# A change to a kernel

A Trainium2 kernel in Tile. Each change is traced through the code before it is run; then its result is given, and at the end why.

## The inputs

From the reference program:

~~~python
D_MODEL = 1024
BATCH = 1
SEQ = 2048
DEPTH = 1
DEC_BATCH = 8
DEC_SEQ = 16
PAST_LEN = 1024
CHUNK = 64
D_SSM = D_MODEL // 2
SSM_CH = 16
SSM_GROUPS = D_SSM // SSM_CH
SSM_STATE = 64
D_ATTN = D_MODEL - D_SSM
HEAD_DIM = 64
N_HEADS = D_ATTN // HEAD_DIM
PAST_CHUNKS = 8
BAND = PAST_CHUNKS + 1
REL_CLIP = 128
N_REL = 2 * REL_CLIP + 1
EPS = 1e-6
NEG_INF = -1e30
DT_MIN = 1e-3
DT_MAX = 1e-1
SPLITS = [D_SSM, 2 * D_SSM, 2 * D_SSM + D_ATTN, 2 * D_SSM + 2 * D_ATTN, 2 * D_SSM + 3 * D_ATTN]
D_IN = 2 * D_SSM + 4 * D_ATTN
kernel_name = "hymba_s5_chunkband_stream_step"
_drawn_inputs = setup_inputs
def setup_inputs(seed: int = 0) -> dict:
    key = jax.random.key(seed)
    ks = jax.random.split(key, 24)
    f32 = jnp.float32
    kv_rows = min(PAST_CHUNKS * CHUNK, PAST_LEN)
    nrm = lambda k, shp: jax.random.normal(k, shp, f32)
    a_im_base = math.pi * jnp.arange(SSM_STATE, dtype=f32)
    return {
        "x_prompt": nrm(ks[0], (BATCH, SEQ, D_MODEL)),
        "x_sample": nrm(ks[1], (DEC_BATCH, DEC_SEQ, D_MODEL)),
        "cache_k": nrm(ks[2], (DEPTH, DEC_BATCH, kv_rows, N_HEADS, HEAD_DIM)),
        "cache_v": nrm(ks[3], (DEPTH, DEC_BATCH, kv_rows, N_HEADS, HEAD_DIM)),
        "state_ssm_re": 0.1 * nrm(ks[4], (DEPTH, DEC_BATCH, SSM_GROUPS, SSM_STATE)),
        "state_ssm_im": 0.1 * nrm(ks[5], (DEPTH, DEC_BATCH, SSM_GROUPS, SSM_STATE)),
        "norm_gain": 1.0 + 0.05 * nrm(ks[6], (DEPTH, D_MODEL)),
        "w_in": nrm(ks[7], (DEPTH, D_MODEL, D_IN)) * D_MODEL ** -0.5,
        "ssm_a_re": -0.5 + 0.01 * nrm(ks[8], (DEPTH, SSM_GROUPS, SSM_STATE)),
        "ssm_a_im": a_im_base + 0.01 * nrm(ks[9], (DEPTH, SSM_GROUPS, SSM_STATE)),
        "ssm_b_re": nrm(ks[10], (DEPTH, SSM_GROUPS, SSM_STATE, SSM_CH)) * (2 * SSM_CH) ** -0.5,
        "ssm_b_im": nrm(ks[11], (DEPTH, SSM_GROUPS, SSM_STATE, SSM_CH)) * (2 * SSM_CH) ** -0.5,
        "ssm_c_re": nrm(ks[12], (DEPTH, SSM_GROUPS, SSM_CH, SSM_STATE)) * SSM_STATE ** -0.5,
        "ssm_c_im": nrm(ks[13], (DEPTH, SSM_GROUPS, SSM_CH, SSM_STATE)) * SSM_STATE ** -0.5,
        "ssm_d": nrm(ks[14], (DEPTH, SSM_GROUPS, SSM_CH)),
        "ssm_log_dt": jax.random.uniform(ks[15], (DEPTH, SSM_GROUPS), f32, math.log(DT_MIN), math.log(DT_MAX)),
        "w_glu": nrm(ks[16], (DEPTH, D_SSM, 2 * D_SSM)) * D_SSM ** -0.5,
        "q_norm_gain": 1.0 + 0.05 * nrm(ks[17], (DEPTH, HEAD_DIM)),
        "k_norm_gain": 1.0 + 0.05 * nrm(ks[18], (DEPTH, HEAD_DIM)),
        "rel_bias": 0.1 * nrm(ks[19], (DEPTH, N_HEADS, N_REL)),
        "w_out": nrm(ks[20], (DEPTH, D_MODEL, D_MODEL)) * D_MODEL ** -0.5,
    }
def setup_inputs(seed=0):
    import zlib
    import numpy as np
    out = dict(_drawn_inputs(seed))
    spreads = {}
    factors = {'ssm_a_re': 3.896,
     'ssm_c_re': 4.059,
     'ssm_c_im': 3.899,
     'q_norm_gain': 8.0,
     'rel_bias': 8.0}
    for name, (base, spread) in spreads.items():
        noise = np.random.default_rng([zlib.crc32(name.encode()), seed]).standard_normal(out[name].shape)
        drawn = base * np.exp(spread * noise) if base else spread * noise
        out[name] = __import__('jax').numpy.asarray(drawn.astype(out[name].dtype))
    for name, factor in factors.items():
        out[name] = (out[name] * factor).astype(out[name].dtype)
    return out
~~~

## The kernel

This version passes the check below. Parts that the changes do not touch are left out, as marked.

~~~python
import math
from contextlib import ExitStack
import concourse.bass as bass
import concourse.tile as tile
from concourse import mybir
F32 = mybir.dt.float32
F32R = mybir.dt.float32r
I32 = mybir.dt.int32
AF = mybir.ActivationFunctionType
OP = mybir.AluOpType
AX = mybir.AxisListType
PSUM = bass.MemoryType.PSUM
DRAM = bass.MemoryType.DRAM
NT = 17
TILES = [16] + list(range(16))
NG, CH, NS = 32, 16, 64
L = 8
NCP = 256
NCS = 16
NB = 8
NH, HD = 8, 64
EPS = 1e-6
GB = 4
MAGIC = 12582912.0
MAGIC12 = 3072.0
BIG = 1e30
def fv(ap):
    return ap.bitcast(F32)
def ap_of(t, offset, pat):
    return bass.AP(tensor=t.tensor, offset=t.offset + offset, ap=pat)
class Build:
    def __init__(self, tc, I, O):
        self.tc, self.nc, self.I, self.O = tc, tc.nc, I, O
        self.flags = {}
        self.stacks = []
    def pool(self, st, name, bufs=1, side="left", space=None):
        kw = {"name": name, "bufs": bufs}
        if space is not None:
            kw["space"] = space
        if space is not DRAM:
            kw["side"] = side
        return st.enter_context(self.tc.tile_pool(**kw))
    def consts(self, st):
        nc, I = self.nc, self.I
        c = self.c = self.pool(st, "const")
        self.psm = self.pool(st, "psm", bufs=2, space=PSUM)
        self.pst = self.pool(st, "pst", bufs=1, space=PSUM)
        d = self.pool(st, "dram", space=DRAM)
        self.u_d = d.tile([NT * 128, 512], F32, name="u_d")
        self.y_d = d.tile([4, CH, 8, NT, 128], F32, name="y_d")
        self.kt_d = d.tile([4, 2, 64, 2, 2048], F32, name="kt_d")
        self.qt_d = d.tile([4, 2, 4, 64, 1024], F32, name="qt_d")
        self.vp_d = d.tile([2048, NH, 2, 64], F32, name="vp_d")
        self.vs_d = d.tile([128, 512], F32, name="vs_d")
        self.ga_d = d.tile([NT * 128, 512], F32, name="ga_d")
        self.gs_d = d.tile([NT * 128, 512], F32, name="gs_d")
        self.mt_d = d.tile([NT, 128, 8, 128], F32, name="mt_d")
        self.ms_d = d.tile([128, 512], F32, name="ms_d")
        self.rl_d = d.tile([NH, 768], F32, name="rl_d")
        self.tl_d = d.tile([NH, 128, 767], F32, name="tl_d")
        ip = c.tile([128, 128], I32, name="ip")
        nc.gpsimd.iota(ip, pattern=[[1, 128]], base=0, channel_multiplier=-1)
        self.ident = c.tile([128, 128], F32, name="ident")
        nc.vector.tensor_scalar(self.ident, ip, 0.0, None, op0=OP.is_equal)
        self.big = ip.bitcast(F32)[0:64, 0:64]
        nc.vector.memset(self.big, BIG)
        self.nhalf = c.tile([128, 8], F32, name="nhalf")
        nc.vector.memset(self.nhalf, -0.5)
        self.gain = c.tile([128, 8], F32, name="gain")
        nc.scalar.dma_start(self.gain, I["norm_gain"])
        self.kg2 = c.tile([128, 1], F32, name="kg2")
        self.qg2 = c.tile([128, 1], F32, name="qg2")
        self.kgrow = c.tile([128, 64], F32, name="kgrow")
        self.ss = c.tile([128, NT], F32, name="ss")
        self.rstd = c.tile([128, NT], F32, name="rstd")
        self.hrstd = c.tile([128, NT], F32, name="hrstd")
        self.ksd = d.tile([128, 4, 128], F32, name="ksd")
        self.qsd = d.tile([128, 4, 128], F32, name="qsd")
    def late_consts(self):
        nc, I = self.nc, self.I
        for s in range(2):
            nc.gpsimd.dma_start(self.kg2[64 * s:64 * s + 64], I["k_norm_gain"].rearrange("o d -> d o"))
            nc.gpsimd.dma_start(self.qg2[64 * s:64 * s + 64], I["q_norm_gain"].rearrange("o d -> d o"))
        nc.gpsimd.dma_start(self.kgrow, ap_of(I["k_norm_gain"], 0, [[0, 128], [1, 64]]))
        self.bias_line()
    PASSES = [("u", "k"), ("v", "q"), ("ga", "gs")]
    NAMES = ["u", "gs", "q", "k", "v", "ga"]
    NR = 5
    def open_fg(self, st):
# ... lines 90 to 92 left out
        I = self.I
        self.chunks = []
        for ps in range(3):
# ... lines 96 to 111 left out
    def load_w(self, n):
        if n < len(self.chunks):
            raw = self.wp.tile([128, 512], F32, tag="wraw", name="wraw", bufs=self.NR)
            self.nc.sync.dma_start(raw, self.chunks[n][1])
            self.raws[n] = raw
    def conv_w(self):
# ... lines 118 to 122 left out
        hi = self.wp.tile([128, 512], F32R, tag="whi", name="whi", bufs=16)
        lo = self.wp.tile([128, 512], F32R, tag="wlo", name="wlo", bufs=16)
# ... lines 125 to 142 left out
    def due(self, start, gap, n):
        self.cq += [start + gap * j for j in range(n)]
    def tick(self):
        self.step += 1
        while self.cq and self.step >= self.cq[0]:
            self.cq.pop(0)
            self.conv_w()
        while self.later and self.later[0][0] <= self.step:
            self.later.pop(0)[2]()
    def defer(self, n, fn):
        self.nd += 1
        self.later.append((self.step + n, self.nd, fn))
        self.later.sort(key=lambda e: e[:2])
    def use_spare(self):
        while self.spare:
            self.spare.pop(0)()
    def mm3(self, z, a, b, w, first, last):
        whi, wlo = w
        mm = self.nc.tensor.matmul
        mm(z, a, whi, start=first, stop=False)
        mm(z, a, wlo, start=False, stop=False)
        mm(z, b, whi, start=False, stop=last)
    def inproj(self):
        nc, I, tc = self.nc, self.I, self.tc
# ... lines 167 to 170 left out
        XR = {}
        def load_tok(t):
            xt = ev.tile([128, 1024], F32, tag="vhl", name="xtok", bufs=1)
            nc.sync.dma_start(xt, x3[t])
            return xt
        def dma_h(i):
            if i >= len(seq):
                return
            ps, t = seq[i]
            raw = hp.tile([128, 8, 128], F32, tag="xraw", name="xraw", bufs=1)
            nc.sync.dma_start(raw, I["xT"][t])
            XR[i] = raw, load_tok(t) if ps == 0 else None
        def sumsq(t, xt):
            nc.scalar.activation(out=xt, in_=xt, func=AF.Square, accum_out=self.ss[:, t:t + 1])
            r = self.rstd[:, t:t + 1]
            nc.gpsimd.tensor_scalar(r, self.ss[:, t:t + 1], 1.0 / 1024, EPS, op0=OP.mult, op1=OP.add)
            nc.gpsimd.tensor_tensor(out=r, in0=r, in1=self.nhalf[:, 0:1], op=OP.pow)
            nc.gpsimd.tensor_scalar(self.hrstd[:, t:t + 1], r, 0.5, None, op0=OP.mult)
        def conv_h(i):
            raw = XR[i][0]
            hi = hp.tile([128, 8, 128], F32R, tag="hhi", name="hhi")
            lo = hp.tile([128, 8, 128], F32R, tag="hlo", name="hlo")
            nc.scalar.activation(out=hi, in_=raw, func=AF.Copy)
            def rest():
                nc.vector.tensor_sub(lo, raw, fv(hi))
                xt = XR.pop(i)[1]
                if xt is not None:
                    sumsq(seq[i][1], xt)
                dma_h(i + 1)
            self.defer(2, rest)
            return hi, lo
        def rows(t):
            return slice(t * 128, (t + 1) * 128)
        def store(n, dst, src):
            self.defer(n, lambda: nc.sync.dma_start(dst, src))
        def ev_plain(g, t, z):
            r = self.rstd[:, t:t + 1]
            if g == "v" and t < 16:
                w = ev.tile([128, NH, 2, 64], F32R, tag="vhl", name="vhl", bufs=1)
# ... lines 210 to 216 left out
            o = ev.tile([128, 512], F32, tag="plain", name="plain")
# ... lines 218 to 227 left out
        def ev_norm(g, t, z):
            r = self.rstd[:, t:t + 1]
            zs = ev.tile([128, 512], F32, tag="zs", name="zs")
            sq = ev.tile([128, 512], F32, tag="sq", name="sq", bufs=1)
            s8 = ev.tile([128, 8], F32, tag="s8", name="s8")
# ... lines 233 to 235 left out
            def power():
                nc.vector.tensor_reduce(s8, sq.rearrange("p (h d) -> p h d", h=8), axis=AX.X, op=OP.add)
                nc.gpsimd.tensor_scalar(s8, s8, 1.0 / 64, EPS, op0=OP.mult, op1=OP.add)
                nc.gpsimd.tensor_tensor(out=s8, in0=s8, in1=self.nhalf, op=OP.pow)
            def scale():
                nc.vector.tensor_mul(z3, z3, s8[:, :, None].to_broadcast([128, 8, 64]))
                if g == "k" and t >= 12:
                    o = ev.tile([128, 512], F32, tag="plain", name="plain")
                    nc.gpsimd.tensor_tensor(out=o.rearrange("p (h d) -> p h d", h=8), in0=z3,
                                            in1=self.kgrow[:, None, :].to_broadcast([128, 8, 64]), op=OP.mult)
                    store(4, self.O["kp"][(t - 12) * 128:(t - 11) * 128] if t < 16 else self.O["ks"], o)
            def turn():
                pt = self.pst.tile([128, 4, 128], F32, tag="tr", name="pt")
# ... lines 249 to 251 left out
                o = ev.tile([128, 4, 2, 128], F32R, tag="kt", name="kt", bufs=1)
# ... lines 253 to 271 left out
        def ev_silu(g, t, z):
            th = ev.tile([128, 512], F32, tag="zs", name="th")
            xs = ev.tile([128, 512], F32, tag="sq", name="xs", bufs=1)
            o = ev.tile([128, 512], F32, tag="plain", name="plain")
# ... lines 276 to 279 left out
            def put():
                nc.sync.dma_start(self.ga_d[rows(t)] if g == "ga" else
                                  self.gs_d[rows(t)].rearrange("(j c) e -> c j e", j=L), o)
                self.flags[g, t] = True
            self.defer(4, put)
        EV = {"u": ev_plain, "v": ev_plain, "k": ev_norm, "q": ev_norm, "ga": ev_silu, "gs": ev_silu}
        x0 = ExitStack()
        p0 = self.pool(x0, "x0")
        raw = [p0.tile([128, 8, 128], F32, name=f"raw{j}") for j in range(2)]
        tok = [p0.tile([128, 1024], F32, name=f"tok{j}") for j in range(2)]
        H0 = [[hp.tile([128, 8, 128], F32R, tag=f"h{x}", name=f"h{x}") for x in ("hi", "lo")] for _ in range(2)]
        def quarter(j, q):
            c = slice(2 * q, 2 * q + 2)
            hi, lo = H0[j]
            nc.scalar.activation(out=hi[:, c], in_=raw[j][:, c], func=AF.Copy)
            nc.vector.tensor_sub(lo[:, c], raw[j][:, c], fv(hi[:, c]))
# ... lines 296 to 302 left out
        warm = self.pst.tile([128, 4, 128], F32, tag="tr", name="warm")
# ... lines 304 to 311 left out
        z0 = [self.psm.tile([128, 512], F32, tag="mm", name="z"),
              self.pst.tile([128, 4, 128], F32, tag="tr", name="z0").rearrange("p a b -> p (a b)")]
# ... lines 314 to 326 left out
        for j in range(2):
            z = self.psm.tile([128, 512], F32, tag="mm", name="z")
# ... lines 329 to 336 left out
        for ps in range(3):
            for ti, t in enumerate(TILES):
# ... lines 339 to 343 left out
                for gi in range(2):
                    g = passes[ps][gi]
                    z = self.psm.tile([128, 512], F32, tag="mm", name="z")
# ... lines 347 to 365 left out
    def exp_dve(self, pool, out, x, w):
        nc = self.nc
        ts, stt = nc.vector.tensor_scalar, nc.vector.scalar_tensor_tensor
        k = pool.tile([128, w], F32, tag="ek", name="ek")
        r = pool.tile([128, w], F32, tag="er", name="er")
        p = pool.tile([128, w], F32, tag="ep", name="ep")
        ki = pool.tile([128, w], I32, tag="eki", name="eki")
# ... lines 373 to 390 left out
        stt(out, p, 1.0, fv(ki), op0=OP.add, op1=OP.mult)
        yield self.C_PREP
    def s5(self):
        nc, I, tc = self.nc, self.I, self.tc
# ... lines 395 to 398 left out
        ps = self.pool(st, "s5ps", side="right", space=PSUM)
        def sgn_tile(name, top, bot):
            a = cp.tile([128, 1], F32, name=name)
            nc.vector.memset(a[0:64], top)
            nc.vector.memset(a[64:128], bot)
            return a
        sgp = sgn_tile("sgp", 1.0, -1.0)
        sgm = sgn_tile("sgm", -1.0, 1.0)
        X = cp.tile([128, NG, CH], F32, name="X")
        Xs = cp.tile([128, NG, CH], F32, name="Xs")
        PB = cp.tile([128, 1280], F32, name="PB")
# ... lines 410 to 412 left out
        ArD = cp.tile([128, NG, 9], F32, name="ArD")
        AiD = cp.tile([128, NG, 9], F32, name="AiD")
        ArS = cp.tile([128, NG, 9], F32, name="ArS")
        AiS = cp.tile([128, NG, 9], F32, name="AiS")
        cb = cp.tile([128, NG, 32], F32, name="cb")
        sb = cp.tile([128, NG, 32], F32, name="sb")
        AH0 = cp.tile([128, NG, NB], F32, name="AH0")
        AH0s = cp.tile([128, NG, NB], F32, name="AH0s")
        rho = cp.tile([128, NG], F32, name="rho")
        FINp = cp.tile([128, NG], F32, name="FINp")
        FINs = cp.tile([128, NB, NG], F32, name="FINs")
        Deye = cp.tile([16, NG, CH], F32, name="Deye")
        pst = ExitStack()
        pp = self.pool(pst, "s5p", side="right")
        PA = pp.tile([128, 1376], F32, name="PA")
# ... lines 428 to 435 left out
        def tiny(name, w=NG):
            return pp.tile([128, w], F32, name=name)
        are, aim, ldt = PA[:, 0:32], PA[:, 32:64], PA[:, 64:96]
# ... lines 439 to 444 left out
        tt(lr, dt, are, op=OP.mult)
# ... lines 446 to 448 left out
        def r12(v):
            m, e = math.frexp(v)
            return math.ldexp(round(m * 4096), e - 12)
# ... lines 452 to 454 left out
        lhr = pp.tile([128, NG], F32R, name="lhr")
# ... lines 456 to 474 left out
        E = 41
        NV = tiny("NV", E)
# ... lines 477 to 480 left out
        f = pp.tile(sh, F32, name="f")
        g = pp.tile(sh, F32, name="g")
        r = pp.tile(sh, F32, name="r")
# ... lines 484 to 506 left out
        MG = pp.tile([128, NG, 9], F32, name="MG")
# ... lines 508 to 527 left out
        tt(den, are, are, op=OP.mult)
# ... lines 529 to 533 left out
        tt(fr, nr, are, op=OP.mult)
# ... lines 535 to 539 left out
        tt(fi, A1i, are, op=OP.mult)
# ... lines 541 to 547 left out
        T1 = pp.tile(shc, F32, name="T1")
# ... lines 549 to 561 left out
        T2 = pp.tile(shb, F32, name="T2")
# ... lines 563 to 575 left out
        for i in range(2):
            t = cp2 = mp.tile([128, GB, 128], F32, name=f"T{i}", bufs=1)
# ... lines 578 to 581 left out
        NBATCH = NG // GB
        def build_a(b):
            gs = slice(b * GB, (b + 1) * GB)
            sha = [128, GB, 9, CH]
            ca = mp.tile(sha, F32, tag="CA", name="CA", bufs=3)
            tmp = mp.tile(sha, F32, tag="btmp", name="btmp", bufs=1)
# ... lines 588 to 592 left out
            vb = mp.tile(shv, F32, tag="bt", name="VBp", bufs=1)
            tmp2 = mp.tile(sha, F32, tag="btmp", name="btmp", bufs=1)
# ... lines 595 to 599 left out
        def build_b(b):
            gs = slice(b * GB, (b + 1) * GB)
            pv = ps.tile([128, GB, 128], F32, tag="ut", name="pv")
            for g in range(GB):
                nc.tensor.transpose(pv[:, g], VBp[b][:, g].rearrange("p j h -> p (j h)"), self.ident)
            vb = mp.tile([128, GB, 128], F32, tag="VB", name="VB")
            nc.scalar.activation(out=vb, in_=pv, func=AF.Copy)
            VB[b] = vb
        def build_c(b):
            pk = ps.tile([128, 128], F32, tag="ut", name="pk")
            for g in range(GB):
                nc.tensor.matmul(pk[32 * g:32 * g + 16], X[:, b * GB + g, :],
                                 CA[b][:, g, 0:8].rearrange("p j h -> p (j h)"), start=True, stop=True,
                                 tile_position=(0, 32 * g))
            KR[b] = pk
        def build_d(b):
            pk = KR[b]
            kr = KR[b] = mp.tile([16, GB, 128], F32, tag="bt", name="kr", bufs=1)
            for g in range(GB):
                nc.scalar.activation(out=kr[:, g], in_=pk[32 * g:32 * g + 16], func=AF.Copy)
            nc.vector.tensor_tensor(out=kr[:, :, 0:16], in0=kr[:, :, 0:16], in1=Deye[:, b * GB:(b + 1) * GB], op=OP.add)
        def build_e(b):
            kr = KR.pop(b)
            for j in range(8):
                nc.sync.dma_start(Tm[b % 2][16 * j:16 * j + 16, :, 16 * j:128], kr[:, :, 0:128 - 16 * j])
        u4 = self.u_d.rearrange("(c j) e -> c j e", j=L)
        BLK = [(0, 128), (128, 128), (256, 16)]
        COL = [16, 144, 0]
        U, P, UT, HP = {}, {}, {}, {}
        def load_u(b, i):
            c0, n = BLK[i]
            u = mp.tile([128, L, GB * CH], F32, tag="U", name="U", bufs=3)
            nc.sync.dma_start(u[0:n], u4[c0:c0 + n, :, b * GB * CH:(b + 1) * GB * CH])
            U[b, i] = u
        def perm_u(b, i):
            n = BLK[i][1]
            u = U.pop((b, i))
            o = mp.tile([128, GB, L, CH], F32, tag="P", name="P")
            src = u[0:n].rearrange("p j (g h) -> p g j h", g=GB)
            nc.scalar.activation(out=o[0:n], in_=src, func=AF.Copy)
            P[b, i] = o.rearrange("p g j h -> p g (j h)")
        def step_a(b, i):
            c0, n = BLK[i]
            if i == 0:
                UT[b] = mp.tile([128, GB, 272], F32, tag="UT", name="UT")
                HP[b] = mp.tile([128, GB, 273], F32, tag="HP", name="HP")
# ... lines 646 to 648 left out
            p = ps.tile([128, GB, 128], F32, tag="ut", name="ut")
# ... lines 650 to 653 left out
        def feed(n):
            def blk(m):
                return m // 3, m % 3
            if n + 3 < 3 * NBATCH:
                load_u(*blk(n + 3))
            if n + 1 < 3 * NBATCH:
                perm_u(*blk(n + 1))
            if n < 3 * NBATCH:
                step_a(*blk(n))
        def tables(q):
            sh = [128, 16, 16]
            co = mp.tile(sh, F32, tag="cos", name="cos", bufs=4)
            si = mp.tile(sh, F32, tag="sin", name="sin", bufs=4)
            tmp = mp.tile(sh, F32, tag="ttmp", name="ttmp", bufs=1)
            def bb(x):
                return x[:, q, None, 0:16].to_broadcast(sh)
            def aa(x):
                return x[:, q, 16:32, None].to_broadcast(sh)
# ... lines 672 to 675 left out
            tmp = mp.tile(sh, F32, tag="ttmp", name="ttmp", bufs=1)
# ... lines 677 to 681 left out
        VV, TB, GG, SV = {}, {}, {}, {}
        def step_b1(b, g):
            v = ps.tile([128, 272], F32, tag="v", name="v", bufs=2)
            nc.tensor.matmul(v, VB[b][:, g], UT[b][:, g], start=True, stop=True)
            VV[b, g] = v
        def step_swap(b, g):
            v = VV[b, g]
            vs = mp.tile([128, 256], F32, tag="vs", name="vs")
            nc.scalar.activation(out=vs[0:64], in_=v[64:128, 16:272], func=AF.Copy)
            nc.scalar.activation(out=vs[64:128], in_=v[0:64, 16:272], func=AF.Copy)
            if g == 0:
                SV[b] = mp.tile([128, GB, 2 * NB], F32, tag="sv", name="sv")
            nc.scalar.activation(out=SV[b][:, g], in_=v[:, 0:16], func=AF.Copy)
            VV[b, g] = v, vs
        def step_rot(b, g):
            q = b * GB + g
            v, vs = VV.pop((b, g))
            co, si = TB.pop(q)
            t1 = mp.tile([128, 256], F32, tag="t1", name="t1", bufs=1)
            t2 = mp.tile([128, 256], F32, tag="t2", name="t2", bufs=1)
            G = mp.tile([128, 256], F32, tag="G", name="G")
            tt(t1, co, v[:, 16:272], op=OP.mult)
            tt(t2, si, vs, op=OP.mult)
            tt(t1, t1, t2, op=OP.add)
            nc.vector.tensor_tensor_scan(G, rho[:, q:q + 1].to_broadcast([128, 256]), t1, 0.0, op0=OP.mult, op1=OP.add)
            GG[b, g] = G, co, si
        def step_gs(b, g):
            G, co, si = GG[b, g]
            Gs = mp.tile([128, 256], F32, tag="Gs", name="Gs", bufs=1)
            nc.scalar.activation(out=Gs[0:64], in_=G[64:128], func=AF.Copy)
            nc.scalar.activation(out=Gs[64:128], in_=G[0:64], func=AF.Copy)
            GG[b, g] = G, Gs, co, si
        def step_h(b, g):
            q = b * GB + g
            G, Gs, co, si = GG.pop((b, g))
            t3 = mp.tile([128, 256], F32, tag="t1", name="t1", bufs=1)
            t4 = mp.tile([128, 256], F32, tag="t2", name="t2", bufs=1)
            tt(t3, co, G, op=OP.mult)
            tt(t4, si, Gs, op=OP.mult)
            tt(HP[b][:, g, 17:273], t3, t4, op=OP.subtract)
        def step_fin(b):
            gs = slice(b * GB, (b + 1) * GB)
            sv = SV.pop(b)
            sw = mp.tile([128, GB, 2 * NB], F32, tag="sw", name="sw", bufs=1)
# ... lines 726 to 731 left out
            x8 = mp.tile(sh, F32, tag="x8", name="x8", bufs=1)
            y8 = mp.tile(sh, F32, tag="y8", name="y8", bufs=1)
# ... lines 734 to 740 left out
        def step_c(b, g):
            if g == 0:
                YS[b] = mp.tile([128, GB, 272], F32, tag="y", name="y", bufs=1)
            p = ps.tile([128, 272], F32, tag="y", name="y", bufs=2)
            nc.tensor.matmul(p, Tm[b % 2][:, g], UT[b][:, g], start=True, stop=False)
            nc.tensor.matmul(p, CA[b][:, g, 1:9].rearrange("p j h -> p (j h)"), HP[b][:, g, 0:272],
                             start=False, stop=True)
            nc.scalar.activation(out=YS[b][:, g], in_=p, func=AF.Gelu_apprx_tanh)
        def step_y(b):
            y = YS.pop(b)
            o0 = (b // 2) * CH * 8 * NT * 128 + (b % 2) * 4 * NT * 128
            for j in range(L):
                nc.sync.dma_start(ap_of(self.y_d, o0 + 16 * j, [[8 * NT * 128, CH], [128, GB * NT], [1, 16]]),
                                  y[16 * j:16 * j + 16].rearrange("p g (t c) -> p (g t) c", c=16))
        SL = self.SL_S5
# ... lines 756 to 826 left out
        pf = ps.tile([32, 128], F32, tag="ut", name="pf")
        nc.tensor.transpose(pf, FINp, self.ident)
        of = mp.tile([32, 128], F32, tag="bt", name="of", bufs=1)
# ... lines 830 to 832 left out
        for i in range(2):
            yield 2500
            pf = ps.tile([128, 128], F32, tag=("y", "v")[i], name="pf2", bufs=2)
            nc.tensor.transpose(pf, FINs[:, 4 * i:4 * i + 4].rearrange("p b g -> p (b g)"), self.ident)
            of = mp.tile([128, 128], F32, tag=("VB", "bt")[i], name="of2", bufs=(2, 1)[i])
# ... lines 838 to 843 left out
    def bias_line(self):
        nc, I = self.nc, self.I
        self.st_line = ExitStack()
        c = self.pool(self.st_line, "line", side="right")
        self.rl = c.tile([NH, 768], F32, name="rl")
        self.rr = c.tile([NH, 257], F32, name="rr")
        nc.gpsimd.dma_start(self.rr, I["rel"])
    def bias_rows(self):
        nc, rl, rr = self.nc, self.rl, self.rr
        nc.vector.tensor_scalar(self.qg2, self.qg2, -0.125, None, op0=OP.mult)
        nc.vector.tensor_scalar(rl[:, 511:768], rr, -1.0, None, op0=OP.mult)
        nc.vector.tensor_scalar(rl[:, 0:511], rr[:, 0:1].to_broadcast([NH, 511]), -1.0, None, op0=OP.mult)
        nc.gpsimd.dma_start(self.rl_d, rl)
        self.st_line.close()
        yield 600
    def bias_copies(self, h):
        dma = self.nc.gpsimd.dma_start
        if h < NH:
            dma(self.tl_d[h], ap_of(self.rl_d, 768 * h, [[0, 128], [1, 767]]))
        if h:
            for p, c in ((64, 0), (0, 576)):
                dma(ap_of(self.tl_d, (h - 1) * 128 * 767 + 127 + 766 * p + c, [[766, 64], [1, 64]]), self.big)
    def decode(self):
        nc, I = self.nc, self.I
        st = ExitStack()
        p = self.pool(st, "dec", side="right", bufs=2)
        ps = self.pool(st, "decps", side="right", space=PSUM)
        Dn = p.tile([128, 528], F32, name="Dn", bufs=1)
        nc.sync.dma_start(Dn, ap_of(self.tl_d, 127, [[128 * 767, NH], [766, 16], [1, 528]]))
        kts = p.tile([128, 4, 128], F32, name="kts", bufs=1)
        nc.sync.dma_start(kts, self.ksd)
        qbd = p.tile([128, 4, NB, 32], F32, name="qbd", bufs=1)
# ... lines 876 to 880 left out
        m0 = p.tile([128, 1], F32, name="m0", bufs=1)
        m1 = p.tile([128, 1], F32, name="m1", bufs=1)
        nc.vector.tensor_reduce(m0, self.ident.rearrange("p (m s i) -> p s m i", m=4, s=2)[:, 0], axis=AX.XY, op=OP.add)
        nc.vector.tensor_scalar(m1, m0, -1.0, 1.0, op0=OP.mult, op1=OP.add)
        KV, SM, PT = {}, {}, {}
        KC = {}
        def load_k(b):
            if b < NB:
                KC[b] = p.tile([128, 4, 512], F32, tag="kc", name="kc", bufs=4)
                nc.sync.dma_start(KC[b], I["kcT"][b])
        def load_v(b):
            if b >= NB:
                return
            vc = p.tile([128, 4, 512], F32, tag="vc", name="vc", bufs=3)
            vn = p.tile([16, 512], F32, tag="vn", name="vn", bufs=3)
            ga = p.tile([128, 64], F32, tag="ga", name="ga", bufs=3)
            nc.sync.dma_start(vc, I["vc"][b].rearrange("(t p) e -> p t e", p=128))
            r0 = 2048 + 16 * b
            nc.sync.dma_start(vn, self.vs_d[16 * b:16 * b + 16, :])
            nc.sync.dma_start(ga, ap_of(self.ga_d, r0 * 512, [[64, NH], [512, 16], [1, 64]]))
            KV[b] = vc, vn, ga
        def qk(b):
            kc = KC.pop(b)
            s = ps.tile([128, 2, 512], F32, tag="s", name="s")
# ... lines 905 to 908 left out
            for m in range(4):
                nc.tensor.matmul(s[32 * m:32 * m + 32, 1, 248:264], qbd[:, m, b, :], kts[:, m, 16 * b:16 * b + 16],
                                 start=True, stop=True, tile_position=(0, 32 * m))
            sn = p.tile([128, 528], F32, tag="sn", name="sn")
            mn = p.tile([128, 4], F32, tag="mn", name="mn", bufs=5)
            nc.vector.tensor_tensor_reduce(out=sn.rearrange("p (a k) -> p a k", a=2), in0=s[:, :, 0:264],
                                           in1=Dn.rearrange("p (a k) -> p a k", a=2), scale=1.0, scalar=3e38,
                                           op0=OP.add, op1=OP.min, accum_out=mn[:, 0:1])
            SM[b] = sn, mn
        def soft(b):
            sn, mn = SM[b]
            pr = p.tile([128, 528], F32, tag="pr", name="pr")
            nc.scalar.activation(out=pr, in_=sn, func=AF.Exp, scale=-1.0, bias=mn[:, 0:1], accum_out=mn[:, 1:2])
            nc.vector.reciprocal(out=mn[:, 1:2], in_=mn[:, 1:2])
            nc.vector.tensor_mul(mn[:, 2:3], mn[:, 1:2], m0)
            nc.vector.tensor_mul(mn[:, 3:4], mn[:, 1:2], m1)
            SM[b] = pr, mn
        def tr(b):
            pr, mn = SM[b]
            t = ps.tile([128, 8, 128], F32, tag="pt", name="pt")
            for k in range(4):
                nc.tensor.transpose(t[:, k], pr[:, 128 * k:128 * k + 128], self.ident)
            nc.tensor.transpose(t[0:16, 4], pr[:, 512:528], self.ident)
            o = p.tile([128, 5, 128], F32, tag="pts", name="pts")
            nc.scalar.activation(out=o[:, 0:4], in_=t[:, 0:4], func=AF.Copy)
            nc.vector.tensor_copy(o[0:16, 4], t[0:16, 4])
            PT[b] = o
        def pv(b):
            vc, vn, ga = KV.pop(b)
            t = PT.pop(b)
            pr, mn = SM.pop(b)
            o = ps.tile([128, 128], F32, tag="o", name="o")
            for k in range(5):
                for m in range(4):
                    r = slice(32 * m, 32 * m + 32)
                    c = slice(128 * m, 128 * m + 128)
                    a, v = (t[:, k, r], vc[:, k, c]) if k < 4 else (t[0:16, 4, r], vn[0:16, c])
                    nc.tensor.matmul(o[r], a, v, start=(k == 0), stop=(k == 4), tile_position=(0, 32 * m))
            od = p.tile([128, 64], F32, tag="od", name="od")
            nc.vector.tensor_scalar(od, o[:, 0:64], mn[:, 2:3], None, op0=OP.mult)
            nc.vector.scalar_tensor_tensor(od, o[:, 64:128], mn[:, 3:4], od, op0=OP.mult, op1=OP.add)
            nc.vector.tensor_mul(od, od, ga)
            return lambda: nc.sync.dma_start(ap_of(self.ms_d, 16 * b * 512, [[64, NH], [512, 16], [1, 64]]), od)
        for b in range(3):
            load_k(b)
            yield self.D_START
        put = None
        for i in range(NB + 3):
# ... lines 957 to 964 left out
            if 0 <= i - 2 < NB:
                tr(i - 2)
                yield 550
            if 0 <= i - 3 < NB:
# ... lines 969 to 972 left out
        mt = p.tile([128, 512], F32, tag="mt", name="mt", bufs=1)
        nc.sync.dma_start(mt, self.ms_d)
        yield 7000
        t = ps.tile([128, 8, 128], F32, tag="pt", name="pt")
        for k in range(4):
            nc.tensor.transpose(t[:, k], mt[:, 128 * k:128 * k + 128], self.ident)
        o = p.tile([128, 5, 128], F32, tag="pts", name="pts")
        nc.scalar.activation(out=o[:, 0:4], in_=t[:, 0:4], func=AF.Copy)
        yield 1000
        nc.sync.dma_start(self.mt_d[16, :, 4:8, :], o[:, 0:4])
        yield self.D_END
        st.close()
    def attention(self):
# ... lines 986 to 988 left out
        ps = self.pool(st, "attps", side="right", space=PSUM)
        KS, Q, VB, BI, GA = {}, {}, {}, {}, {}
        S, PR, PT, SUM, OT, GT = {}, {}, {}, {}, {}, {}
        units = [(m, G) for G in range(4) for m in range(4)]
        heads = [2 * m + s for m, G in units for s in range(2)]
        def bias(n):
            if n < len(heads):
                b = p.tile([128, 640], F32, tag="bias", name="bias", bufs=3)
                nc.sync.dma_start(b, ap_of(self.tl_d, heads[n] * 128 * 767 + 127, [[766, 128], [1, 640]]))
                BI[n] = b
        def load_k(n, old):
            m, G = units[n]
            if n not in KS:
                KS[n] = p.tile([128, 2, 1024], F32R, tag="ks", name="ks")
            if G or not old:
                c = 0 if old else 512
                nc.sync.dma_start(fv(KS[n][:, :, c:c + 512]),
                                  ap_of(self.kt_d, m * 128 * 4096 + 512 * (G - old), [[4096, 128], [2048, 2], [1, 512]]))
        def load_q(n, x):
            m, G = units[n]
            Q[n, x] = p.tile([128, 2, 512], F32R, tag=f"q{x}", name=f"q{x}")
            q = fv(Q[n, x]).rearrange("p s t -> p (s t)")
            src = ap_of(self.qt_d, ((2 * m + x) * 4 + G) * 64 * 1024, [[1024, 64], [1, 1024]])
            for r in (0, 64):
                nc.sync.dma_start(q[r:r + 64], src)
        def load_v(n, old):
            m, G = units[n]
            if n not in VB:
                VB[n] = p.tile([128, 8, 2, 128], F32R, tag="vhl", name="vhl")
            if G or not old:
                c = 0 if old else 4
                r = 512 * (G - old)
                nc.sync.dma_start(fv(VB[n][:, c:c + 4]), self.vp_d[r:r + 512, 2 * m:2 * m + 2]
                                  .rearrange("(t p) s x d -> p t s (x d)", p=128))
        def load_ga(n):
            m, G = units[n]
            GA[n] = p.tile([128, 4, 128], F32, tag="ga", name="ga")
            nc.sync.dma_start(GA[n], self.ga_d[512 * G:512 * G + 512, 128 * m:128 * m + 128]
                              .rearrange("(t p) e -> p t e", p=128))
        def loads(n):
            return [lambda: load_k(n, 1), lambda: load_k(n, 0), lambda: load_q(n, 0), lambda: load_q(n, 1),
                    lambda: load_v(n, 1), lambda: load_v(n, 0)]
        def span(x):
            n, s, a = x
            return a if units[n][1] else 4
        def qk(x):
            n, s, a = x
            j0 = span(x)
            w = (a + 5 - j0) * 128
            parts = [(0, w)] if w <= 512 else [(0, 320), (320, 320)]
            ps_s = ps.tile([128, 2, 512], F32, tag="s", name="s")
            for bank, (c, wp) in enumerate(parts):
                c0 = 128 * j0 + c
                for x2 in range(2):
                    nc.tensor.matmul(ps_s[:, bank, 0:wp], Q[n, x2][:, s, 128 * a:128 * a + 128],
                                     KS[n][:, s, c0:c0 + wp], start=(x2 == 0), stop=(x2 == 1))
            sn = p.tile([128, 640], F32, tag="sn", name="sn")
            mn = p.tile([128, 1], F32, tag="mn", name="mn")
            b = BI[2 * n + s][:, 640 - w:640]
            if len(parts) == 2:
                o, i0, i1 = (sn.rearrange("p (a k) -> p a k", a=2), ps_s[:, :, 0:320],
                             b.rearrange("p (a k) -> p a k", a=2))
            else:
                o, i0, i1 = sn[:, 0:w], ps_s[:, 0, 0:w], b
            nc.vector.tensor_tensor_reduce(out=o, in0=i0, in1=i1, scale=1.0, scalar=3e38, op0=OP.add, op1=OP.min,
                                           accum_out=mn)
            S[x] = sn, mn, w
        def soft(x):
            n, s, a = x
            sn, mn, w = S.pop(x)
            if n not in SUM:
                SUM[n] = p.tile([128, 4, 2], F32, tag="sum", name="sum")
            nc.scalar.activation(out=sn[:, 0:w], in_=sn[:, 0:w], func=AF.Exp, scale=-1.0, bias=mn,
                                 accum_out=SUM[n][:, a, s:s + 1])
            PR[x] = sn
        def tr(x, gate):
            n, s, a = x
            j0 = span(x)
            w = a + 5 - j0
            pr = PR.pop(x)
            t = ps.tile([128, 8, 128], F32, tag="pt", name="pt")
            for k in range(w):
                nc.tensor.transpose(t[:, k], pr[:, 128 * k:128 * k + 128], self.ident)
            if gate is not None:
                gate_b(gate, t[:, 6:8])
            if a == 0:
                PT[n, s] = [p.tile([128, 20, 128], F32R, tag=f"pt{y}", name=f"pt{y}", bufs=1) for y in "hl"]
            h, l = (v[:, 4 * a + j0:5 * a + 5] for v in PT[n, s])
            nc.scalar.activation(out=h, in_=t[:, 0:w], func=AF.Copy)
            post.append(lambda: nc.vector.tensor_tensor(out=l, in0=t[:, 0:w], in1=fv(h), op=OP.subtract))
        def pv(n, s, y):
            if y == 0:
                OT[n, s] = ps.tile([128, 4, 128], F32, tag="o", name="o")
            o = OT[n, s]
            js = [4] + [j for j in range(0 if units[n][1] else 5, 8) if j != 4]
            t = PT[n, s][y]
            for j in js:
                a0, a1 = max(0, j - 4), min(3, j) + 1
                nc.tensor.matmul(o[:, a0:a1], VB[n][:, j, s, :], t[:, 3 * a0 + j + a0:4 * (a1 - 1) + j + 1:4],
                                 start=(y == 0 and j == 4), stop=(y == 1 and j == js[-1]), skip_group_check=True)
            if y == 0:
                return
            if s == 0:
                OT[n] = p.tile([128, 4, 128], F32, tag="ot", name="ot")
            mine, other = ((slice(0, 64), slice(64, 128)), (slice(64, 128), slice(0, 64)))[s]
            tmp = p.tile([128, 4, 128], F32, tag="tmp", name="tmp", bufs=1)
            nc.scalar.activation(out=tmp[mine], in_=o[other], func=AF.Copy)
            ot = OT[n]
            post.append(lambda: nc.vector.tensor_tensor(out=ot[mine], in0=o[mine], in1=tmp[mine], op=OP.add))
        def gate_a(n):
            sm = SUM.pop(n)
            g = GA.pop(n)
            nc.vector.reciprocal(out=sm, in_=sm)
            g4 = g.rearrange("p t (s d) -> p t s d", s=2)
            nc.gpsimd.tensor_tensor(out=g4, in0=g4, in1=sm[:, :, :, None].to_broadcast([128, 4, 2, 64]), op=OP.mult)
            GT[n] = g
        def gate_b(gate, t):
            n, h = gate
            m, G = units[n]
            for a in range(2):
                nc.tensor.transpose(t[:, a], GT[n][:, 2 * h + a], self.ident)
            o = p.tile([128, 2, 128], F32, tag="mo", name="mo")
            ot = OT[n]
            P = 2 * G + h
            def put():
                nc.sync.dma_start(self.mt_d[2 * P:2 * P + 2, :, 4 + m, :].rearrange("t p q -> p t q"), o)
                if m == 3:
                    self.flags["att", P] = True
            def mul():
                nc.vector.tensor_mul(o, ot[:, 2 * h:2 * h + 2], t)
                late.append(put)
            post.append(mul)
        subs = [(n, s, a) for n in range(len(units)) for s in range(2) for a in range(4)]
        SL = self.SL_ATT
        post, late = [], []
        def flush():
            while late:
                late.pop(0)()
            while post:
                post.pop(0)()
        for f in loads(0):
            f()
# ... lines 1131 to 1135 left out
        N = len(subs)
        last = len(units) - 1
        tail = {N: (last - 1, 1), N + 2: (last, 0), N + 3: (last, 1)}
        for i in range(N + 6):
            self.att_left = N + 6 - i
            if i < N:
                x = subs[i]
                while not self.flags.get(("ga", 4 * units[x[0]][1] + 3)):
                    yield None
                qk(x)
                yield self.W_QT * SL
                flush()
            done = i >= 2 and subs[i - 2][2] == 3 if i - 2 < N else False
            if done:
                n, s, a = subs[i - 2]
# ... lines 1151 to 1157 left out
                flush()
            gate = None
            if i % 4 == 0 and i >= 12 and i < N:
                gate = (i - 12) // 8, (i - 12) // 4 % 2
            elif i in tail:
                gate = tail[i]
            if 0 <= i - 1 < N:
                tr(subs[i - 1], gate)
                gate = None
                yield self.W_QT * SL
                flush()
                self.use_spare()
            if gate is not None:
                gate_b(gate, ps.tile([128, 8, 128], F32, tag="pt", name="pt")[:, 6:8])
                yield self.W_QT * SL
                flush()
            if i < N and not done:
                soft(x)
            if i >= 8 and i % 8 == 0:
# ... lines 1177 to 1191 left out
    def glu_load(self, t):
        y = self.ev.tile([128, 512], F32, tag="zs", name="y")
        self.nc.sync.dma_start(y.rearrange("p (k x) -> p k x", k=4),
                               self.y_d[:, :, :, (t + 1) % NT].rearrange("k h g x -> (h g) k x"))
        self.GY[t] = y
    def glu_conv(self, t):
        nc = self.nc
        y = self.GY.pop(t).rearrange("p (k x) -> p k x", k=4)
        hi = self.hp.tile([128, 8, 128], F32R, tag="hhi", name="yh")
        lo = self.hp.tile([128, 8, 128], F32R, tag="hlo", name="yl")
        nc.scalar.activation(out=hi[:, 0:4], in_=y, func=AF.Copy)
        self.defer(1, lambda: nc.vector.tensor_tensor(out=lo[:, 0:4], in0=y, in1=fv(hi[:, 0:4]), op=OP.subtract))
        self.GY[t] = hi, lo
    def glu(self):
        nc = self.nc
        W, Z = self.W, {}
        def out(t):
            ms = Z.pop(t)
            pt = self.pst.tile([128, 4, 128], F32, tag="tr", name="tm")
            for k in range(4):
                nc.tensor.transpose(pt[:, k], ms[:, 128 * k:128 * k + 128], self.ident)
            o = self.ev.tile([128, 8, 128], F32, tag="kt", name="mo", bufs=1)[:, 0:4]
            nc.scalar.activation(out=o.rearrange("p k (c j) -> p k c j", j=L),
                                 in_=pt.rearrange("p k (j c) -> p k c j", j=L), func=AF.Copy, scale=0.5)
            self.defer(2, lambda: nc.sync.dma_start(self.mt_d[t, :, 0:4, :], o))
        for i, t in enumerate(TILES):
            if i == 0:
# ... lines 1219 to 1224 left out
            g = self.ev.tile([128, 512], F32, tag="plain", name="gs")
            nc.gpsimd.dma_start(g, self.gs_d[128 * t:128 * t + 128])
            z = {}
            for f in (1, 0):
                z[f] = self.psm.tile([128, 512], F32, tag="mm", name="z")
                for k in range(4):
# ... lines 1231 to 1234 left out
                    if f == 1 and k == 1:
                        if i + 1 < NT:
                            self.glu_conv(TILES[i + 1])
                        else:
                            self.out_conv(0)
                        if i + 2 < NT:
# ... lines 1241 to 1244 left out
                if f == 1:
                    th = self.ev.tile([128, 512], F32, tag="sq", name="th", bufs=1)
                    nc.scalar.activation(out=th, in_=z[1], func=AF.Tanh, scale=0.5)
            ms = self.ev.tile([128, 1024], F32, tag="vhl", name="ms", bufs=1)[:, 0:512]
            nc.vector.scalar_tensor_tensor(ms, th, 1.0, z[0], op0=OP.add, op1=OP.mult)
            Z[t] = ms
            if i + 1 < NT:
                self.defer(1, lambda ms=ms, g=g: nc.gpsimd.tensor_tensor(out=ms, in0=ms, in1=g, op=OP.mult))
        nc.vector.tensor_tensor(out=ms, in0=ms, in1=g, op=OP.mult)
        self.defer(4, lambda: out(TILES[-1]))
    def out_load(self, i):
        m = self.hp.tile([128, 8, 128], F32, tag="xraw", name="mt", bufs=1)
        self.nc.sync.dma_start(m, self.mt_d[TILES[i]])
        self.OM[i] = m
    def out_conv(self, i):
        m = self.OM.pop(i)
        hi = self.hp.tile([128, 8, 128], F32R, tag="hhi", name="mh")
        lo = self.hp.tile([128, 8, 128], F32R, tag="hlo", name="ml")
        self.nc.scalar.activation(out=hi, in_=m, func=AF.Copy)
        self.defer(2, lambda: self.nc.gpsimd.tensor_tensor(out=lo, in0=m, in1=fv(hi), op=OP.subtract))
        self.OH[i] = hi, lo
    def outproj(self):
        nc, I, O = self.nc, self.I, self.O
        x3 = I["x"].rearrange("(t p) d -> t p d", p=128)
        M, H = self.OM, self.OH
        load, conv = self.out_load, self.out_conv
        def ready(i):
            return i < NT and (TILES[i] == 16 or ("att", TILES[i] // 2) in self.flags)
        def ahead(i):
            if i + 1 not in H and i + 1 in M:
                conv(i + 1)
                def more():
                    if ready(i + 2):
                        load(i + 2)
                self.defer(3, more)
            elif i + 1 not in H and ready(i + 1):
                load(i + 1)
        for i, t in enumerate(TILES):
            while i not in H:
                if i in M:
                    conv(i)
                    while self.later:
                        self.later.pop(0)[2]()
                elif ready(i):
                    load(i)
                else:
                    yield 500
            hi, lo = H.pop(i)
            for f in range(2):
                c = slice(512 * f, 512 * f + 512)
                x = self.ev.tile([128, 512], F32, tag="zs", name="x")
                nc.sync.dma_start(x, x3[t][:, c])
                z = self.psm.tile([128, 512], F32, tag="mm", name="z")
# ... lines 1298 to 1306 left out
                o = self.ev.tile([128, 512], F32, tag="plain", name="o")
                dst = O["yp"][128 * t:128 * t + 128, c] if t < 16 else O["ys"][:, c]
                def put(o=o, z=z, x=x, dst=dst):
                    nc.vector.tensor_tensor(out=o, in0=z, in1=x, op=OP.add)
                    if self.flags.get("att"):
                        nc.sync.dma_start(dst, o)
                    else:
                        self.defer(1, lambda: nc.sync.dma_start(dst, o))
                self.spare.append(put)
                if self.flags.get("att"):
                    self.use_spare()
    R_PREP, R_S5, R_DEC = 0.27, 0.42, 0.75
    MARGIN = 0
    att_left = 136
    C_PREP = 400
    T_SCALE, T_TURN = 8, 14
    WARM = 24
    A_START = 2
    W_PV, W_QT = 0.3, 1.2
    T_LW = 2
    D_START = 4000
    D_END = 2500
    SL_S5, SL_ATT = 800, 660
    def background(self):
        yield 3000
        yield from self.bias_rows()
        yield from self.s5()
        while not self.flags.get(("ga", 16)):
            yield None
        yield from self.decode()
        self.flags["dec"] = True
        yield from self.attention()
    def foreground(self):
        yield from self.inproj()
        yield from self.glu()
        yield from self.outproj()
    def ratio(self):
        if self.busy:
            return 0.0
        if not self.flags.get("u"):
            return self.R_PREP
        if not self.flags.get("y"):
            return self.R_S5
        if not self.flags.get("dec"):
            return self.R_DEC
        left = 1224 - 64 - self.MARGIN - self.step
        return min(2.0, max(0.5, self.att_left * 2.5 * self.SL_ATT / (650.0 * max(left, 1))))
# ... lines 1354 to 1379 left out
    def rows(v):
        return v.reshape(64, -1)
    def dup(top, bot):
        return np.concatenate([top, bot], axis=0)
    are, aim = g["ssm_a_re"][0].T, g["ssm_a_im"][0].T
# ... lines 1385 to 1405 left out
OUTS = {
# ... lines 1407 to 1410 left out
SHAPES = [(1, 2048, 1024), (8, 16, 1024), (1, 1, 512, 8, 64), (1, 1, 512, 8, 64), (1, 1, 32, 64), (1, 1, 32, 64),
          (1, 8, 16, 8, 64), (1, 8, 16, 8, 64), (1, 8, 32, 64), (1, 8, 32, 64)]
def kernel(**inputs):
# ... lines 1414 to 1417 left out
    arrays, I, O = {}, {}, {}
    for name, a in lay.items():
        arrays[f"in_{name}_dram"] = a
        I[name] = nc.dram_tensor(f"in_{name}_dram", a.shape, mybir.dt.from_np(a.dtype), kind="ExternalInput").ap()
    for i, (name, shape) in enumerate(OUTS.items()):
        O[name] = nc.dram_tensor(f"out_{i}_dram", shape, F32, kind="ExternalOutput").ap()
# ... lines 1424 to 1428 left out
~~~

## The check

Each version is built for the chip and then run in the instruction-level simulator with its race detector on. The run must end, and the outputs must be finite and agree with the reference within bounds. A version can fail by a data race, a semaphore race, a deadlock, NaN or inf, wrong values, a read of memory that it has not written, or a refusal by the build. The simulator fills memory that was never written with NaN and refuses most reads of bytes that still belong to an earlier tile. Tile gives a tile its slot at its first write; tiles of one tag take their slots in the order in which the code first writes them, while other ready work may be reordered; a deadlock over slots is found when the kernel is built.

## Change 1, to the kernel above

~~~diff
--- before.py
+++ after.py
@@ -1066,16 +1066,28 @@
             j0 = span(x)
             w = a + 5 - j0
             pr = PR.pop(x)
-            t = ps.tile([128, 8, 128], F32, tag="pt", name="pt")
-            for k in range(w):
+            v = min(w, 4)
+            t = ps.tile([128, 4, 128], F32, tag="pt", name="pt")
+            for k in range(v):
                 nc.tensor.transpose(t[:, k], pr[:, 128 * k:128 * k + 128], self.ident)
-            if gate is not None:
-                gate_b(gate, t[:, 6:8])
+            r = None
+            if w > v or gate is not None:
+                r = self.pst.tile([128, 4, 128], F32, tag="tr", name="pr")
+                if w > v:
+                    nc.tensor.transpose(r[:, 0], pr[:, 512:640], self.ident)
+                if gate is not None:
+                    gate_b(gate, r[:, 2:4])
             if a == 0:
                 PT[n, s] = [p.tile([128, 20, 128], F32R, tag=f"pt{y}", name=f"pt{y}", bufs=1) for y in "hl"]
-            h, l = (v[:, 4 * a + j0:5 * a + 5] for v in PT[n, s])
-            nc.scalar.activation(out=h, in_=t[:, 0:w], func=AF.Copy)
-            post.append(lambda: nc.vector.tensor_tensor(out=l, in0=t[:, 0:w], in1=fv(h), op=OP.subtract))
+            c0 = 4 * a + j0
+            parts = ([(c0 + 4, 1, r)] if w > v else []) + [(c0, v, t)]
+            for c, m, src in parts:
+                nc.scalar.activation(out=PT[n, s][0][:, c:c + m], in_=src[:, 0:m], func=AF.Copy)
+            def low():
+                for c, m, src in parts:
+                    h, l = (x[:, c:c + m] for x in PT[n, s])
+                    nc.vector.tensor_tensor(out=l, in0=src[:, 0:m], in1=fv(h), op=OP.subtract)
+            post.append(low)
         def pv(n, s, y):
             if y == 0:
                 OT[n, s] = ps.tile([128, 4, 128], F32, tag="o", name="o")
@@ -1168,7 +1180,7 @@
                 flush()
                 self.use_spare()
             if gate is not None:
-                gate_b(gate, ps.tile([128, 8, 128], F32, tag="pt", name="pt")[:, 6:8])
+                gate_b(gate, self.pst.tile([128, 4, 128], F32, tag="tr", name="pr")[:, 2:4])
                 yield self.W_QT * SL
                 flush()
             if i < N and not done:
~~~

### Trace

1. The hunks in order.
 - tr: `t` shrinks from [128,8,128] (4 KiB, two banks) to [128,4,128] (one bank) under tag "pt" of attps. Up to four transposes go into it.
 - tr: a new tile `r`, [128,4,128], tag "tr" of `self.pst` (bufs=1), holds block 4 at `r[:, 0]` and the gate transposes at `r[:, 2:4]`.
 - tr: the ScalarE copy into PT[n,s][0] becomes one or two copies driven by `parts`. The subtract becomes `low`, appended to `post`.
 - Main loop: the stand-alone tail gate also takes its tile from `self.pst`, tag "tr".

2. PSUM space. psm has two slots of tag "mm", so 2 banks; pst has 1; attps had s 2, pt 2, o 1, which totals 8. With pt at 1 the total is 7. [128,4,128] fp32 is 2048 bytes per partition, exactly one bank. It fits.

3. Indices.
 - `span` gives j0=a when G>0, so w=a+5-a=5, v=4, c0=4a+a=5a. `parts` is [(5a+4,1,r),(5a,4,t)]. For a=0 the columns are 4 and 0..3; for a=3 they are 19 and 15..18. The old slice was `4 * a + j0:5 * a + 5`, 5a to 5a+5, the same five columns.
 - For G=0, j0=4 and w=a+1. a=0 gives w=1, c0=4, column 4; a=3 gives w=4, c0=16, columns 16..19, the old 16:20. No block goes to `r`, and `w > v` is false.
 - Block 4 reads `pr[:, 512:640]`, which is 128*4 to 128*5. `sn` is 640 wide and w=640 whenever G>0, so soft wrote all of it.

4. Can unwritten bytes of `r` be read? Three cases: block only (column 0 written, `src[:, 0:1]` read), gate only (columns 2, 3 written and read by `mul`), both. Column 1 is never read. When only the gate is present, `parts` holds no entry with r. The partial reads always match the writes.

5. Late binding in `low`. It looks up `PT[n, s]` when called, where the old lambda held h and l. Could the entry have changed? It is assigned only at `if a == 0` of the same (n,s). tr(subs[i-1]) is followed in the same trip by `yield` and `flush()`, while pv on that pair starts only on the next trip, behind `subs[i - 2][2] == 3`. `low` has run by then. Its `c, m, src` are its own locals, and `h, l` are unpacked at once; `parts` is a fresh list per call. The names resolve correctly.

6. Gate operands. `gate_b` takes a two-block view in both forms, and r[:, 2:4] has two blocks. It transposes `GT[n][:, 2 * h + a]`. At i=12 the gate is (0,0); unit 0's last sub is index 7, handled as done at i=9, and its add into OT goes through `post`. At i=128=N, the tail gives (14,1), also the formula's value, and tr(subs[127], gate) still takes it. At N+2 and N+3 the stand-alone branch serves (15,0) and (15,1). The order in `post` stays mul, then the subtract.

7. The shared "tr" slot is the largest alteration. The foreground's glu uses the same slot: `pt = self.pst.tile([128, 4, 128], F32, tag="tr", name="tm")`, interleaved while attention yields. Trace order can be: r's transposes and copy, `yield`, glu's `pt` transposes, then `low` and `mul` at flush. So pt needs a slot whose previous tile still has readers written later in the code. Can that cycle? pt's first write waits for r's release, hence for `low` and `mul`.
 - `low` needs t, r and h, all written earlier by code, and at a=0 a slot for PT's second tile. That slot is held by the previous pair's PT, read by pv matmuls of the done branch, which stands before `tr` in the trip (its body, lines 1151 to 1157, is left out).
 - - `mul` needs ot (written in earlier trips) and a slot of "mo", freed by an earlier `put`, a DMA queued by `late`.
 None of these needs glu's pt, its ms or its o. Other ready work may be reordered on PE and VectorE, so `low` can go ahead of the blocked transposes. No cycle forms.

8. The reverse direction: r waits for a glu pt. In `out`, the pt is written by four transposes and read by one ScalarE copy, both emitted together. That copy needs the "kt" slot, freed by the earlier tile's deferred store `self.mt_d[t, :, 0:4, :]`, which by data waits only on its own tile. The transposes need ms, from glu's matmuls, its VectorE `scalar_tensor_tensor` and the product after it, which have no tie by data to attention's r. After glu the printed outproj lines use tag "mm" instead. ev_norm's `turn` also uses "tr"; its body is partly left out, and k and q precede the ga pass that decode waits for.

9. "mm" slots. outproj's `put` of z is released by `use_spare`, called after the flush in tr, and at the end by flags. That call is untouched, and put reads only z and x. By data, a "tr" wait does not hold it.

10. Bank hazards. ScalarE reads r[:, 0:1] while VectorE's `mul` reads r[:, 2:4] of the same bank. The Trainium skill's PSUM page counts even two readers as a collision on one bank and quadrant. Both accesses are on one tile, and Tile serializes same-bank pairs of two engines within a tensor. The gate's PE writes and ScalarE's read of r are ordered by the same tracker. Consecutive owners of the bank are separated by the release.

11. Accumulation state. The fp32 transposes now run in the pst bank, where glu's own fp32 transposes already run. No accumulation group lives there during attention; pv's group is in "o", a different bank. By the PSUM page, `first_mm` clears only bits within its own bank, so o's sum is untouched.

12. Operand legality: PE writes PSUM; ScalarE and VectorE read PSUM. `low` has one PSUM input (src) and one SBUF input (h); `mul` also has one of each. gpsimd touches none of it. Outputs are [128,m,128] on both sides.

13. Weighing: no definite fault was found. The riskiest new access is the hold on the single "tr" slot across a yield. It closes because `post.append(low)` and `mul` depend only on earlier-written tiles, followed by `flush()`. The forecast is a pass, with residual doubt about slot scheduling and the omitted pv lines.

Verdict before the run: it passes the check (chance of passing: 84 in 100).

### Result

The version deadlocked.

~~~text
DeadlockException: Deadlock detected!
Tile tm_8949 (needed by I-8950, InstMatmult from kernel.py::1224) is waiting for a slot of tag 'tr' of pool 'pst' (bufs=1); all of that tag's slots are held by pr_8894.
If the tiles on a line above must be live at the same time, raise bufs= for their tag or give some of them another tag.
  line 1436, in kernel: with tile.TileContext(nc) as tc, tc.manual_schedule():
~~~

## Trying a fix

The message says that glu's `tm_8949`, first written by the transposes of `out`, wants the one "tr" slot of `pst`, which attention's `pr_8894` holds. The change put `r` under that tag but left its VectorE readers in `post`. `tr` writes `r`, attention yields, `out` can issue its transposes, and only then does `flush()` issue `low` or `mul`, whose reads `r`'s release needs. Step 7 relied on those later reads overtaking; under `tc.manual_schedule()` the run shows they do not. A repair must issue every reader of `r` before the yield. `low` for block 4 and `mul`, in both gate paths, can run at once: their operands are already written. That keeps the smaller footprint, whereas a private tag in `attps` would spend the freed bank. `t` may stay in `post`, since only attention uses "pt".

~~~diff
--- before.py
+++ after.py
@@ -1084,9 +1084,10 @@
             for c, m, src in parts:
                 nc.scalar.activation(out=PT[n, s][0][:, c:c + m], in_=src[:, 0:m], func=AF.Copy)
-            def low():
-                for c, m, src in parts:
-                    h, l = (x[:, c:c + m] for x in PT[n, s])
-                    nc.vector.tensor_tensor(out=l, in0=src[:, 0:m], in1=fv(h), op=OP.subtract)
-            post.append(low)
+            def low(c, m, src):
+                h, l = (x[:, c:c + m] for x in PT[n, s])
+                nc.vector.tensor_tensor(out=l, in0=src[:, 0:m], in1=fv(h), op=OP.subtract)
+            if w > v:
+                low(*parts[0])
+            post.append(lambda: low(c0, v, t))
         def pv(n, s, y):
             if y == 0:
@@ -1130,5 +1131,5 @@
                 nc.vector.tensor_mul(o, ot[:, 2 * h:2 * h + 2], t)
                 late.append(put)
-            post.append(mul)
+            mul()
         subs = [(n, s, a) for n in range(len(units)) for s in range(2) for a in range(4)]
         SL = self.SL_ATT
~~~

Every read of a "pr" tile now precedes the next yield, so glu can claim the slot afterwards. Columns and the total of 7 banks stay as they were. `mul` needs `ot`, whose additions were flushed in earlier trips; its `put` moves to the next flush, still after `mul`. The remaining risk is the left-out done branch, which must issue the second `pv` before `tr` rewrites "ptl", and another hidden slot wait. A pass is likely. Chance of passing: 88 in 100.

The patched version passed the check.

The pass confirms that issuing `r`'s readers before the yield closes the deadlock; the patched version was not run on a chip. It does not prove either hunk alone, nor which reader was outstanding. The patch cures the fault and keeps the 7 banks, but gives up the freedom to issue foreground work between those transposes and `low` or `mul`. The try's "must" is too strong: the private tag in `attps` that it names would bring the total back to 8 banks, which fit, and would keep glu off the slot; it was not run.

## Why change 1 failed

A one-slot tag passes on only when the last reader of the tile that holds it has finished, so under a hand-placed order a write from the other generator must not come between where the reader's engine has, in front of that reader, work that can need what stands behind the blocked write. The rule comes from slot release under a hand-placed order. Before the change, `t` came from `attps` tag "pt", which only attention takes, and attention flushes before taking the next one.

On a chip. The build stops while the instructions are being ordered, so no program exists and nothing reaches a chip.

The trace in hindsight. Step 7 went wrong. It wrote down the failing sequence, then closed it with "so `low` can go ahead of the blocked transposes". It asked only whether `low` and `mul` need glu's tiles by data or through a slot. It did not ask what VectorE work glu issues between the yield and the flush, such as `nc.vector.scalar_tensor_tensor(ms, th, 1.0, z[0], op0=OP.add, op1=OP.mult)`, which can need matmuls behind the stuck transposes. That link is inferred: the line of `glu` that calls `out` for all tiles but the last is left out, and the message names the waiting tile and the holder but not the instruction that held the reader back.

The printed code gives the clue: `defer`, `tick`, `yield` and `post` place each instruction by hand, and in `glu` the only reader of `pt` follows its transposes with no yield between.

Step 13 repeated the false closure. Step 8 treated the opposite direction and its conclusion stands. The bank count of 7, the column indices and the gate numbers recount correctly. The patched version leaves them as they were.

To carry over. When a tile moves to a one-slot tag that another interleaved generator also takes, check that every reader of it, deferred closures included, is issued before any yield across which that generator can write its own tile of the tag; absence of a data dependence on the other generator's tile is not enough under a hand-written order.
